# Split loading of the last expert-weight quad in each two-pair cycle, with its landing semaphores and wait counts

A Trainium2 kernel in raw Bass, reviewed for correctness before it was run.

## The reference

~~~python
import math
import jax, jax.numpy as jnp
from jax import lax
import numpy as np
D_MODEL = 1024
BATCH = 1
SEQ = 256
DEPTH = 1
ROPE_THETA = 10000.0
NORM_EPS = 1e-6
Q_BLOCK = 128
MLA_HEADS = 8
MLA_NOPE_DIM = 64
MLA_ROPE_DIM = 32
MLA_QK_DIM = MLA_NOPE_DIM + MLA_ROPE_DIM
MLA_V_DIM = 64
MLA_Q_LORA = 768
MLA_KV_LORA = 256
MLA_WIDTH = MLA_HEADS * MLA_V_DIM
DIFF_HEADS = 4
DIFF_HEAD_DIM = 64
DIFF_V_DIM = 2 * DIFF_HEAD_DIM
DIFF_WIDTH = DIFF_HEADS * DIFF_V_DIM
N_BRANCHES = 2
IN_WIDTH = MLA_Q_LORA + MLA_KV_LORA + MLA_ROPE_DIM + 3 * DIFF_WIDTH + N_BRANCHES * D_MODEL
N_EXPERTS = 32
TOP_K = 4
D_EXPERT = D_MODEL
SWIGLU_ALPHA = 1.702
SWIGLU_LIMIT = 7.0
kernel_name = 'hybrid_mla_diffattn_gated_moe'
def rms_norm(x, g):
    xf = x.astype(jnp.float32)
    y = xf * lax.rsqrt(jnp.mean(xf * xf, axis=-1, keepdims=True) + NORM_EPS)
    return (y * g.astype(jnp.float32)).astype(x.dtype)
def rope_tables(seq, dim):
    inv_freq = 1.0 / (ROPE_THETA ** (jnp.arange(0, dim, 2, dtype=jnp.float32) / dim))
    ang = jnp.arange(seq, dtype=jnp.float32)[:, None] * inv_freq[None, :]
    return jnp.cos(ang), jnp.sin(ang)
def apply_rope(x, cos, sin):
    xf = x.astype(jnp.float32)
    x1, x2 = jnp.split(xf, 2, axis=-1)
    c = cos[None, :, None, :]
    s = sin[None, :, None, :]
    return jnp.concatenate([x1 * c - x2 * s, x2 * c + x1 * s], axis=-1).astype(x.dtype)
def causal_block_attention(q, k, v, scale):
    b, s, h, dq = q.shape
    dv = v.shape[-1]
    nb = s // Q_BLOCK
    q_blocks = q.reshape(b, nb, Q_BLOCK, h, dq).transpose(1, 0, 2, 3, 4)
    key_pos = jnp.arange(s)
    def one_block(args):
        q_blk, blk = args
        sc = jnp.einsum('bqhd,bkhd->bhqk', q_blk, k, preferred_element_type=jnp.float32) * scale
        q_pos = blk * Q_BLOCK + jnp.arange(Q_BLOCK)
        mask = key_pos[None, :] <= q_pos[:, None]
        sc = jnp.where(mask[None, None], sc, -jnp.inf)
        p = jax.nn.softmax(sc, axis=-1)
        return jnp.einsum('bhqk,bkhd->bqhd', p.astype(v.dtype), v)
    out = lax.map(one_block, (q_blocks, jnp.arange(nb)))
    return out.transpose(1, 0, 2, 3, 4).reshape(b, s, h, dv)
def mla_branch(q_lat, kv_lat, k_pe, q_lat_norm, kv_lat_norm, w_uq, w_ukv, q_norm, k_norm, cos, sin):
    b, s, _ = q_lat.shape
    q = (rms_norm(q_lat, q_lat_norm) @ w_uq).reshape(b, s, MLA_HEADS, MLA_QK_DIM)
    kv = (rms_norm(kv_lat, kv_lat_norm) @ w_ukv).reshape(b, s, MLA_HEADS, MLA_NOPE_DIM + MLA_V_DIM)
    k_nope, v = kv[..., :MLA_NOPE_DIM], kv[..., MLA_NOPE_DIM:]
    k_pe = jnp.broadcast_to(k_pe[:, :, None, :], (b, s, MLA_HEADS, MLA_ROPE_DIM))
    k = jnp.concatenate([k_nope, k_pe], axis=-1)
    q = rms_norm(q, q_norm)
    k = rms_norm(k, k_norm)
    q = jnp.concatenate([q[..., :MLA_NOPE_DIM], apply_rope(q[..., MLA_NOPE_DIM:], cos, sin)], axis=-1)
    k = jnp.concatenate([k[..., :MLA_NOPE_DIM], apply_rope(k[..., MLA_NOPE_DIM:], cos, sin)], axis=-1)
    o = causal_block_attention(q, k, v, 1.0 / math.sqrt(MLA_QK_DIM))
    return o.reshape(b, s, MLA_WIDTH)
def diff_branch(q, k, v, q_norm, k_norm, lq1, lk1, lq2, lk2, subln, lambda_init, cos, sin):
    b, s, _ = q.shape
    q = rms_norm(q.reshape(b, s, 2 * DIFF_HEADS, DIFF_HEAD_DIM), q_norm)
    k = rms_norm(k.reshape(b, s, 2 * DIFF_HEADS, DIFF_HEAD_DIM), k_norm)
    q = apply_rope(q, cos, sin)
    k = apply_rope(k, cos, sin)
    v = jnp.repeat(v.reshape(b, s, DIFF_HEADS, DIFF_V_DIM), 2, axis=2)
    o = causal_block_attention(q, k, v, 1.0 / math.sqrt(DIFF_HEAD_DIM))
    o = o.reshape(b, s, DIFF_HEADS, 2, DIFF_V_DIM)
    lam = (jnp.exp(jnp.sum(lq1.astype(jnp.float32) * lk1.astype(jnp.float32)))
           - jnp.exp(jnp.sum(lq2.astype(jnp.float32) * lk2.astype(jnp.float32)))
           + lambda_init)
    o = o[..., 0, :] - lam.astype(o.dtype) * o[..., 1, :]
    o = rms_norm(o, subln) * (1.0 - lambda_init)
    return o.reshape(b, s, DIFF_WIDTH)
def moe_ffn(h, w_router, b_router, w1, b1, w2, b2):
    b, s, d = h.shape
    t = h.reshape(b * s, d)
    logits = (t @ w_router).astype(jnp.float32) + b_router.astype(jnp.float32)
    top_val, top_idx = lax.top_k(logits, TOP_K)
    top_w = jax.nn.softmax(top_val, axis=-1)
    gates = jnp.einsum('nk,nke->ne', top_w, jax.nn.one_hot(top_idx, N_EXPERTS, dtype=jnp.float32)).astype(h.dtype)
    out = jnp.zeros_like(t)
    for e in range(N_EXPERTS):
        u = t @ w1[e] + b1[e]
        glu = jnp.minimum(u[:, :D_EXPERT], SWIGLU_LIMIT)
        lin = jnp.clip(u[:, D_EXPERT:], -SWIGLU_LIMIT, SWIGLU_LIMIT)
        a = glu * jax.nn.sigmoid(SWIGLU_ALPHA * glu) * (lin + 1.0)
        out = out + gates[:, e:e + 1] * (a @ w2[e] + b2[e])
    return out.reshape(b, s, d)
def setup_inputs(seed: int = 0) -> dict:
    key = jax.random.key(seed)
    ks = jax.random.split(key, 32)
    f32 = jnp.float32
    def w(k, shape, fan_in):
        return jax.random.normal(k, shape, f32) * (fan_in ** -0.5)
    def gain(k, shape):
        return 1.0 + 0.01 * jax.random.normal(k, shape, f32)
    L = DEPTH
    return {
        'x': jax.random.normal(ks[0], (BATCH, SEQ, D_MODEL), f32),
        'attn_norm': gain(ks[1], (L, D_MODEL)),
        'w_in': w(ks[2], (L, D_MODEL, IN_WIDTH), D_MODEL),
        'mla_q_lat_norm': gain(ks[3], (L, MLA_Q_LORA)),
        'mla_kv_lat_norm': gain(ks[4], (L, MLA_KV_LORA)),
        'mla_w_uq': w(ks[5], (L, MLA_Q_LORA, MLA_HEADS * MLA_QK_DIM), MLA_Q_LORA),
        'mla_w_ukv': w(ks[6], (L, MLA_KV_LORA, MLA_HEADS * (MLA_NOPE_DIM + MLA_V_DIM)), MLA_KV_LORA),
        'mla_q_norm': gain(ks[7], (L, MLA_QK_DIM)),
        'mla_k_norm': gain(ks[8], (L, MLA_QK_DIM)),
        'diff_q_norm': gain(ks[9], (L, DIFF_HEAD_DIM)),
        'diff_k_norm': gain(ks[10], (L, DIFF_HEAD_DIM)),
        'diff_lambda_q1': 0.1 * jax.random.normal(ks[11], (L, DIFF_HEAD_DIM), f32),
        'diff_lambda_k1': 0.1 * jax.random.normal(ks[12], (L, DIFF_HEAD_DIM), f32),
        'diff_lambda_q2': 0.1 * jax.random.normal(ks[13], (L, DIFF_HEAD_DIM), f32),
        'diff_lambda_k2': 0.1 * jax.random.normal(ks[14], (L, DIFF_HEAD_DIM), f32),
        'diff_subln': gain(ks[15], (L, DIFF_V_DIM)),
        'w_branch_mla': w(ks[16], (L, MLA_WIDTH, D_MODEL), MLA_WIDTH),
        'w_branch_diff': w(ks[17], (L, DIFF_WIDTH, D_MODEL), DIFF_WIDTH),
        'w_out': w(ks[18], (L, D_MODEL, D_MODEL), D_MODEL),
        'ffn_norm': gain(ks[19], (L, D_MODEL)),
        'w_router': w(ks[20], (L, D_MODEL, N_EXPERTS), D_MODEL),
        'b_router': 0.01 * jax.random.normal(ks[21], (L, N_EXPERTS), f32),
        'w_mlp1': w(ks[22], (L, N_EXPERTS, D_MODEL, 2 * D_EXPERT), D_MODEL),
        'b_mlp1': 0.01 * jax.random.normal(ks[23], (L, N_EXPERTS, 2 * D_EXPERT), f32),
        'w_mlp2': w(ks[24], (L, N_EXPERTS, D_EXPERT, D_MODEL), D_EXPERT),
        'b_mlp2': 0.01 * jax.random.normal(ks[25], (L, N_EXPERTS, D_MODEL), f32),
    }
def reference(x, attn_norm, w_in, mla_q_lat_norm, mla_kv_lat_norm, mla_w_uq, mla_w_ukv,
              mla_q_norm, mla_k_norm, diff_q_norm, diff_k_norm, diff_lambda_q1, diff_lambda_k1,
              diff_lambda_q2, diff_lambda_k2, diff_subln, w_branch_mla, w_branch_diff, w_out,
              ffn_norm, w_router, b_router, w_mlp1, b_mlp1, w_mlp2, b_mlp2):
    s = x.shape[1]
    cos_mla, sin_mla = rope_tables(s, MLA_ROPE_DIM)
    cos_diff, sin_diff = rope_tables(s, DIFF_HEAD_DIM)
    split_points = list(np.cumsum([MLA_Q_LORA, MLA_KV_LORA, MLA_ROPE_DIM,
                                   DIFF_WIDTH, DIFF_WIDTH, DIFF_WIDTH, D_MODEL]))
    h = x
    for i in range(DEPTH):
        lambda_init = 0.8 - 0.6 * math.exp(-0.3 * i)
        xn = rms_norm(h, attn_norm[i])
        proj = xn @ w_in[i]
        q_lat, kv_lat, k_pe, dq, dk, dv, gate_a, gate_b = jnp.split(proj, split_points, axis=-1)
        o_a = mla_branch(q_lat, kv_lat, k_pe, mla_q_lat_norm[i], mla_kv_lat_norm[i], mla_w_uq[i],
                         mla_w_ukv[i], mla_q_norm[i], mla_k_norm[i], cos_mla, sin_mla)
        o_b = diff_branch(dq, dk, dv, diff_q_norm[i], diff_k_norm[i], diff_lambda_q1[i], diff_lambda_k1[i],
                          diff_lambda_q2[i], diff_lambda_k2[i], diff_subln[i], lambda_init, cos_diff, sin_diff)
        merged = (jax.nn.sigmoid(gate_a) * (o_a @ w_branch_mla[i])
                  + jax.nn.sigmoid(gate_b) * (o_b @ w_branch_diff[i]))
        h = h + merged @ w_out[i]
        h = h + moe_ffn(rms_norm(h, ffn_norm[i]), w_router[i], b_router[i],
                        w_mlp1[i], b_mlp1[i], w_mlp2[i], b_mlp2[i])
    return h
_drawn_inputs = setup_inputs
def setup_inputs(seed=0):
    import zlib
    import numpy as np
    out = dict(_drawn_inputs(seed))
    spreads = {}
    factors = {'mla_q_lat_norm': 8.0,
     'mla_kv_lat_norm': 4.33,
     'mla_q_norm': 8.0,
     'mla_k_norm': 3.612,
     'b_mlp1': 23.136,
     'b_mlp2': 79.861,
     'diff_q_norm': 8.0,
     'diff_k_norm': 8.0,
     'diff_lambda_k1': 3.49,
     'diff_lambda_q2': 3.69,
     'diff_lambda_k2': 5.262,
     'diff_subln': 8.0,
     'ffn_norm': 4.896,
     'b_router': 8.0}
    for name, (base, spread) in spreads.items():
        noise = np.random.default_rng([zlib.crc32(name.encode()), seed]).standard_normal(out[name].shape)
        drawn = base * np.exp(spread * noise) if base else spread * noise
        out[name] = __import__('jax').numpy.asarray(drawn.astype(out[name].dtype))
    for name, factor in factors.items():
        out[name] = (out[name] * factor).astype(out[name].dtype)
    return out
~~~

## The kernel before

This version passed the check below.

Parts that the change does not touch are left out, as marked.

~~~python
import math
from contextlib import ExitStack
import numpy as np
import concourse.bass as bass
from concourse import mybir
F32 = mybir.dt.float32
F32R = mybir.dt.float32r
I32 = mybir.dt.int32
ALU = mybir.AluOpType
ACT = mybir.ActivationFunctionType
AX = mybir.AxisListType
P = 128
SEQ, D = 256, 1024
NM = SEQ // P
KD = D // P
EPS = 1e-6
HA, NOPE, ROPE_A, VA = 8, 64, 32, 64
QK_A = NOPE + ROPE_A
Q_LORA, KV_LORA = 768, 256
KQ, KKV = Q_LORA // P, KV_LORA // P
HD, DD = 4, 64
SUB, DV = 2 * HD, 2 * DD
WA, WD = HA * VA, HD * DV
LAMBDA_INIT = 0.8 - 0.6 * math.exp(-0.3 * 0)
E, TOP_K, F = 32, 4, D
ALPHA, LIMIT = 1.702, 7.0
SLOTS = 64
ROUNDS = SEQ // SLOTS
PAIRS = E // 2
JOBS = ROUNDS * PAIRS
COLS = ROUNDS * E + 2
O_Q, O_KV = 0, Q_LORA
O_DQ = Q_LORA + KV_LORA + ROPE_A
O_DK, O_DV, O_GATE = O_DQ + WD, O_DQ + 2 * WD, O_DQ + 3 * WD
KVW = KV_LORA + ROPE_A
HALF = 512
RING, SLOT = 12, 2048
HEAD_RING = 8
BUFFERS = RING - 1 - HEAD_RING
HEAD_HOMES, HI_HOMES = (0, 1, 2, 3, 6, 7, 8, 9), (4, 5, 10)
DOUBLE, QUAD = 2 * SLOT, 4 * SLOT
EXTRA = 2
WIDE = RING // 2 + EXTRA
QUADS = WIDE // 2
ONCE = (46, 47, 59)
WIDE_FROM = 20
FRONT_PAIRS = 5
UP_HALVED = 7
QUARTER = HALF // 2
UNITS = ((0, 0), (1, 0), (0, 1), (1, 1), (2, 0), (2, 1), (3, 0), (3, 1))
Y_BANKS, SCATTER_BANKS = (4, 5, 6, 7), ((0, 1), (2, 3), (0, 1), (4, 5))
STORES = 6
WARM = 11
FIRST_PARTS, FIRST_BANKS = (range(2), range(2, 6), range(6, KD)), (6, 7, 5)
JOB_CHUNKS = 3 * KD // 2
CYCLE = 2 * JOB_CHUNKS
FRONT, LAST = FRONT_PAIRS * JOB_CHUNKS, (PAIRS - FRONT_PAIRS) // 2
assert CYCLE % WIDE == 0 and ONCE[2] == FRONT - 1 and FRONT_PAIRS + 2 * LAST + 1 == PAIRS
BIG = 1e30
QKA_ORDER = (0, 4, 1, 5, 2, 6, 3, 7)
SENTINEL = 3e38
FAR = 1024.0
# ... lines 63 to 74 left out
    return out
HEAD = head_chunks()
NHEAD = len(HEAD)
FREE_AT = NHEAD - 6, NHEAD - 4, NHEAD - 3, NHEAD - 2, NHEAD, NHEAD
HALF_FREE = {3: NHEAD - 5, 4: NHEAD - 4, 5: NHEAD - 3, 6: NHEAD - 1}
SPLIT = [n for n, c in enumerate(HEAD) if c[0] not in ("w_uq", "w_ukv")]
def ring_place(n):
    return n - NHEAD - sum(c < n - NHEAD for c in ONCE)
def slot_of(n):
    if n - NHEAD in ONCE:
        return WIDE + ONCE.index(n - NHEAD)
    return ring_place(n) % WIDE
HALVED = [n for n in range(NHEAD, NHEAD + FRONT)
          if n - NHEAD not in ONCE and (slot_of(n) in HALF_FREE and ring_place(n) < WIDE or WIDE <= ring_place(n) < WIDE + 4)]
def in_quad(n):
    return WIDE_FROM <= n - NHEAD and n - NHEAD not in ONCE and (n ^ 1) - NHEAD not in ONCE
def transfers(s, end):
    return sum(2 if n in HALVED else 0 if in_quad(n) and n % 2 else 1 for n in range(NHEAD, end) if slot_of(n) == s)
def lap_of(n):
    return transfers(slot_of(n), n + 1)
QUAD_0 = (slot_of(NHEAD + FRONT - 2) // 2 + 1) % QUADS
assert NHEAD % 2 == 0 and all(slot_of(n) % 2 == n % 2 for n in range(NHEAD, NHEAD + FRONT - 1) if n - NHEAD not in ONCE)
def first_laps(s):
    return transfers(s, NHEAD + FRONT)
def quad_slot(at):
    return 2 * ((QUAD_0 + at) % QUADS)
def quad_lap(at):
    return first_laps(quad_slot(at)) + (QUAD_0 + at) // QUADS + (1 if (QUAD_0 + at) % QUADS >= QUAD_0 else 0)
def end_slot(c):
    return quad_slot(c // 2) + c % 2
def end_lap(c):
    if c % 2 == 0:
        return quad_lap(c // 2) + JOB_CHUNKS // QUADS * LAST
    return first_laps(end_slot(c)) + sum(end_slot(i) == end_slot(c) for i in range(c + 1))
UP = [n for n, c in enumerate(HEAD) if c[0] in ("w_uq", "w_ukv")]
HEAD_AT = [P * sum(nk * cols for _, _, nk, _, cols in HEAD[:n]) for n in range(NHEAD)]
def chunk_index(matrix, k, c0):
    return next(n for n, (w, k0, nk, c, _) in enumerate(HEAD) if (w, c) == (matrix, c0) and k0 <= k < k0 + nk)
def build(nc, x, x_turned, g_turned, q_lat_norm, kv_lat_norm, b1, b2, head_w, expert_q, last_q, rows, out):
    ctx = ExitStack()
    with ctx:
        def sb(name, cols, dt=F32, parts=P):
            return ctx.enter_context(nc.sbuf_tensor(name, [parts, cols], dt))
        sems = {}
        def sem(name):
            if name not in sems:
                sems[name] = ctx.enter_context(nc.semaphore(name))
            return sems[name]
        with nc.sbuf_tensor("ring_s", [P, RING * SLOT], F32R) as ring_s, \
             nc.sbuf_tensor("feat_s", [P, KD * SEQ], F32R) as feat_s, \
             nc.sbuf_tensor("acc_0", [P, NM * D], F32), nc.sbuf_tensor("tok_s", [P, NM * D], F32R) as tok_s, \
             nc.sbuf_tensor("gate_s", [P, NM * 2 * D], F32R) as gate_s, \
             nc.sbuf_tensor("pool_s", [P, SLOT], F32R) as pool_s:
            pass
        ring = sb("ring", RING * SLOT)
        feat_r = sb("feat_r", KD * SEQ)
        acc_r = sb("acc_r", NM * D)
        tok_r = sb("tok_r", NM * D)
        gate_r = sb("gate_r", NM * 2 * D)
        pool_r = sb("pool_r", 2 * SLOT + NM * (2 * HA * QK_A + Q_LORA + KVW))
        latT_r, v_r = pool_r[:, 0:SLOT], pool_r[:, SLOT:2 * SLOT]
        lat_0 = 2 * SLOT + NM * 2 * HA * QK_A
        qka_r, lat_r = pool_r[:, 2 * SLOT:lat_0], pool_r[:, lat_0:]
        qkT_r = sb("qkT_r", 2 * HA * SEQ)
        late_r = sb("late_r", DOUBLE + 3 * HALF)
        soft_end = NM * 2 * WD + 6 * 3 * P
        qkd_r, soft_r = late_r[:, 0:NM * 2 * WD], late_r[:, NM * 2 * WD:soft_end]
        mask, scratch_m = late_r[:, soft_end:soft_end + 3 * P], late_r[:, soft_end + 3 * P:soft_end + 3 * P + 4 * DD]
        partial = late_r[:, DOUBLE + 3 * HALF - SEQ:]
        rows_sb = sb("rows_sb", sum(ROW_PARTS))
        cuts = [sum(ROW_PARTS[:i]) for i in range(len(ROW_PARTS) + 1)]
        tab, g_qkd, g_qka, lam_in, g_sub, b_rt, w_rt, g_ffn = (rows_sb[:, a:b] for a, b in zip(cuts, cuts[1:]))
        v3 = lambda t, a: t.rearrange("p (a b) -> p a b", a=a)
# ... lines 148 to 166 left out
        pick = g_sub.rearrange("p (e s) -> p e s", e=2)
        spare = pool_r[:, 2 * DOUBLE:2 * DOUBLE + 3 * NM * P]
        onehot = spare[:, 0:NM * P].rearrange("p (m e s) -> p m e s", m=NM, e=2)
        gated = spare[:, NM * P:2 * NM * P].rearrange("p (m e s) -> p m e s", m=NM, e=2)
        gatedT = spare[:, 2 * NM * P:]
        b2_end = pool_r[0:2 * E, 2 * DOUBLE + 3 * NM * P:2 * DOUBLE + 3 * NM * P + HALF // 2]
        b2_sb = lam_in[0:2 * E, :], b2_end
        xT = v3(feat_r[:, 0:KD * P], KD)
        glu, sig, lin = (late_r[:, DOUBLE + i * HALF:DOUBLE + (i + 1) * HALF] for i in range(3))
        act_out = lin
        aT = [v3(feat_r[:, KD * P + i * HALF:KD * P + (i + 1) * HALF], 4) for i in range(2)]
        y_sb = late_r[:, DOUBLE:DOUBLE + D]
        fold = sb("fold", E)
        ident, before, ones = sb("ident", P), sb("before", P), sb("ones", P)
# ... lines 181 to 201 left out
        bank = [ctx.enter_context(nc.psum_tensor(f"bank{i}", [P, HALF], F32)) for i in range(8)]
        landed = [sem(f"landed{s}") for s in range(WIDE + len(ONCE))]
        head_landed = [sem(f"head_landed{s}") for s in range(HEAD_RING)]
        ring_used = sem("ring_used")
        unit_landed = head_landed + [sem("last_landed")]
        HEADS_LANDED = 16 * (NHEAD // HEAD_RING)
        extra = [pool_r[:, 0:DOUBLE], pool_r[:, DOUBLE:2 * DOUBLE]]
        once = [gate_r[:], qkT_r[:], late_r[:, 0:DOUBLE]]
        def head_slot(n, cols=SLOT):
            s = HEAD_HOMES[n % HEAD_RING]
            return ring[:, s * SLOT:s * SLOT + cols]
        def slot(n):
            s = slot_of(n)
            if s < EXTRA:
                return extra[s]
            return ring[:, (s - EXTRA) * DOUBLE:(s - EXTRA + 1) * DOUBLE] if s < WIDE else once[s - WIDE]
        def split_views(n):
            _, _, nk, _, cols = HEAD[n]
# ... lines 220 to 224 left out
            return ring_s[:, hi:hi + nk * cols], lo
        def quad(at):
            q = (QUAD_0 + at) % QUADS
            return pool_r[:, 0:QUAD] if q == 0 else ring[:, (q - 1) * QUAD:q * QUAD]
        def load_expert_chunk(eng, n, c, pair):
            half = slice(c % 2 * DOUBLE, (c % 2 + 1) * DOUBLE)
            eng.dma_start(slot(n), expert_q[pair, c // 2, :, half]).then_inc(landed[slot_of(n)], 16)
        def weights_at(t):
            return (2 * t if t < HD else t + HD) % 4
# ... lines 234 to 241 left out
        def _(sp):
# ... lines 243 to 265 left out
            def load_half(n, a):
                pair, c = (n - NHEAD) // JOB_CHUNKS, (n - NHEAD) % JOB_CHUNKS
                part = slice(c % 2 * DOUBLE + a * SLOT, c % 2 * DOUBLE + (a + 1) * SLOT)
                sp.dma_start(slot(n)[:, a * SLOT:(a + 1) * SLOT], expert_q[pair, c // 2, :, part])\
                  .then_inc(landed[slot_of(n)], 16)
            firsts = [n for n in range(NHEAD, NHEAD + FRONT) if n - NHEAD not in ONCE]
            for n in firsts:
                place, s_ = ring_place(n), slot_of(n)
                if in_quad(n):
                    if n % 2 == 0:
                        pair, c = (n - NHEAD) // JOB_CHUNKS, (n - NHEAD) % JOB_CHUNKS
                        last = next(i for i in range(NHEAD, n) if i - NHEAD not in ONCE and ring_place(i) == place + 1 - WIDE)
                        sp.wait_ge(ring_used, last + 1)
                        home = pool_r[:, 0:QUAD] if s_ == 0 else ring[:, (s_ - EXTRA) * DOUBLE:(s_ - EXTRA) * DOUBLE + QUAD]
                        sp.dma_start(home, expert_q[pair, c // 2]).then_inc(landed[s_], 16)
                    continue
                if place >= WIDE:
                    before_n = next(i for i in range(NHEAD, n) if i - NHEAD not in ONCE and ring_place(i) == place - WIDE)
                    if n in HALVED:
                        sp.wait_ge(sem("half_used"), place - WIDE + 1)
                        load_half(n, 0)
                    sp.wait_ge(ring_used, before_n + 1)
                elif s_ == 0:
                    sp.wait_ge(sem("valued"), HD + HA)
                elif s_ == 1:
                    sp.wait_ge(sem("qka_turned"), HA)
                    sp.wait_ge(sem("o_turned"), 4)
                else:
                    if n in HALVED:
                        sp.wait_ge(ring_used, HALF_FREE[s_])
                        load_half(n, 0)
                    sp.wait_ge(ring_used, FREE_AT[s_ - EXTRA])
                if n in HALVED:
                    load_half(n, 1)
                else:
                    load_expert_chunk(sp, n, (n - NHEAD) % JOB_CHUNKS, (n - NHEAD) // JOB_CHUNKS)
            def load_pair(i, pair, cycle):
                for c in range(0, JOB_CHUNKS, 2):
                    at = (i * JOB_CHUNKS + c) // 2
                    sp.wait_ge(ring_used, CYCLE * cycle + NHEAD + FRONT + 2 * at + 1 - WIDE + 1)
                    sp.dma_start(quad(at), expert_q[pair, c // 2]).then_inc(landed[quad_slot(at)], 16)
            with sp.Fori(0, LAST) as j:
                for i in range(2):
                    load_pair(i, FRONT_PAIRS + 2 * j + i, j)
            def end_home(c):
                return quad(c // 2)[:, c % 2 * DOUBLE:(c % 2 + 1) * DOUBLE]
            for c in range(KD):
                sp.wait_ge(ring_used, NHEAD + FRONT + CYCLE * LAST + c - WIDE + 1)
                at = c % 2 * DOUBLE
                if c == UP_HALVED:
                    sp.dma_start(end_home(c)[:, 0:SLOT], expert_q[PAIRS - 1, c // 2, :, at:at + SLOT]).then_inc(sem("up_landed"), 16)
                    sp.dma_start(end_home(c)[:, SLOT:], expert_q[PAIRS - 1, c // 2, :, at + SLOT:at + DOUBLE])\
                      .then_inc(landed[end_slot(c)], 16)
                else:
                    sp.dma_start(end_home(c), expert_q[PAIRS - 1, c // 2, :, at:at + DOUBLE]).then_inc(landed[end_slot(c)], 16)
            for u, (q, part) in enumerate(UNITS):
                c = KD + u // 2
                home = end_home(c)[:, u % 2 * SLOT:(u % 2 + 1) * SLOT]
                if u % 2 == 0:
                    sp.wait_ge(ring_used, NHEAD + FRONT + CYCLE * LAST + c - WIDE + 1)
                if u < len(UNITS) - 1:
                    sp.dma_start(home, last_q[q, part]).then_inc(unit_landed[u], 16)
                else:
                    for a in range(2):
                        cols = slice(a * SLOT // 2, (a + 1) * SLOT // 2)
                        sp.dma_start(home[:, cols], last_q[q, part, :, cols]).then_inc(unit_landed[u + a], 16)
            sp.wait_ge(sem("counted"), 1)
            most = sp.value_load(fullest_i[0:1, 0:1], min_val=0, max_val=SEQ)
            for q, cols in ((1, slice(0, HALF)), (2, slice(HALF, HALF + QUARTER)), (3, slice(HALF + QUARTER, D))):
                for m in range(NM):
                    sp.wait_ge(sem("quarter_added"), NM * q + m + 1)
                    sp.dma_start(out[m * P:(m + 1) * P, cols], acc[:, m, cols]).then_inc(sem("stored"), 16)
            sp.wait_ge(sem("stored"), 16 * STORES)
            with sp.If(most > SLOTS):
                for c in range(KD, JOB_CHUNKS, 2):
                    sp.sem_inc(landed[end_slot(c)], 16)
                with sp.Fori(1, ROUNDS) as r:
                    with sp.If(most > r * SLOTS):
# ... lines 344 to 436 left out
        def _(pe):
            def turn(dst, src, rows=P):
                return pe.transpose(dst, src, ident[0:rows, 0:rows])
            def split_part(banks, n, ks, ms=range(NM)):
# ... lines 441 to 452 left out
                if ks[-1] == k0 + nk - 1 and ms[-1] == NM - 1:
                    mm.then_inc(ring_used, 1)
                elif ks[-1] == kmax - 1 and (name, HEAD[n][3]) == ("w_out", HALF):
                    mm.then_inc(sem("h_first"), 1)
            def split_product(banks, chunks):
# ... lines 458 to 469 left out
            def first_part(n, ks, hi_sem, hi_count, lo_sem, lo_count):
# ... lines 471 to 474 left out
                for left, right in ((0, hi), (1, hi), (0, lo)):
                    if left == 1:
                        pe.wait_ge(sem("x_lo"), ks[-1] + 1)
                    elif right is lo:
                        pe.wait_ge(sem(lo_sem), lo_count)
                    for k in ks:
# ... lines 481 to 507 left out
            HQ = HA * QK_A // 2
            def up_part(b, n, k, first, m, c, at, ends):
                hi, lo = (v3(v, HEAD[n][2]) for v in split_views(n))
                for left, right in ((0, hi), (0, lo), (1, hi)):
                    mm = pe.matmul(b, latT[left][:, k, m * P:(m + 1) * P], right[:, at, c],
                                   start=(first and left == 0 and right is hi), stop=(ends and left == 1),
                                   skip_group_check=True)
# ... lines 515 to 567 left out
            def values(t):
# ... lines 569 to 576 left out
                pe.matmul(b[:, 0:n], pT[:, 0:P], v_of(0), start=True, stop=True, skip_group_check=True)
                pe.matmul(b[:, n:2 * n], pT[:, P:2 * P], v_of(0), start=True, stop=False, skip_group_check=True)
                pe.matmul(b[:, n:2 * n], pT[:, 2 * P:3 * P], v_of(1), start=False, stop=True, skip_group_check=True)\
                  .then_inc(sem("valued"), 1)
            def gate_part(s, m, ks=(0, 1)):
# ... lines 582 to 586 left out
            HEADS = SUB + HA
# ... lines 588 to 627 left out
            for p_, i in enumerate(QKA_ORDER):
                if p_ in (4, 5):
                    pe.wait_ge(sem("headed"), HD - 5 + p_)
                elif p_ >= 6:
                    pe.wait_ge(sem("gates_copied"), p_ - 3)
                for a in range(2):
# ... lines 634 to 704 left out
            def first_gather(m, ks):
                for k in ks:
                    part = next(i for i, part in enumerate(FIRST_PARTS) if k in part)
                    at = k - FIRST_PARTS[part][0]
                    mm = pe.matmul(bank[FIRST_BANKS[part]][:, at * P:(at + 1) * P], t_sb[:, m, k * P:(k + 1) * P],
                                   onehot[:, m].rearrange("p e s -> p (e s)"),
                                   start=(m == 0 and at == 0), stop=(m == 1), skip_group_check=True)
                    if m == 1 and k == FIRST_PARTS[part][-1]:
                        mm.then_inc(sem("gathered"), 1)
            def start_u(f, j, start=True):
                pe.wait_ge(sem("pick_ready"), j + 1)
                for g in range(2):
                    q = slice((2 * g + f) * E, (2 * g + f + 1) * E)
                    pe.matmul(bank[2 * f + g][:], pick[q].rearrange("p e s -> p (e s)"), b1_sb[q, :],
                              start=start, stop=False, skip_group_check=True)
            split_part((bank[2], bank[3]), n + 2, range(KD // 2), (0,))
            split_part((bank[2], bank[3]), n + 3, range(KD // 2, KD - 2), (0,))
# ... lines 722 to 753 left out
            pe.wait_ge(sem("h_ready"), 4)
            pe.matmul(bank[3][:, 0:E], ones[:], chosen_v[:, 0], start=True, stop=False, skip_group_check=True)
            for a in range(2):
                pe.wait_ge(sem("h_ready"), 4 + a)
# ... lines 758 to 763 left out
            pe.wait_ge(sem("t_scaled"), 1)
            pe.wait_ge(sem("first_onehot"), 1)
            first_gather(0, (0, 1))
            logits(1)
            first_gather(0, range(2, 6))
            pe.wait_ge(sem("chosen"), NM)
            pe.matmul(bank[3][:, 0:E], before[:], chosen_v[:, 1], start=False, stop=True, skip_group_check=True)\
              .then_inc(sem("places"), 1)
            first_gather(0, range(6, KD))
            pe.wait_ge(sem("t_scaled"), NM)
            pe.wait_ge(sem("onehot_ready"), 1)
            first_gather(1, range(4))
            def count_tokens():
                for m in range(NM):
                    mm = pe.matmul(bank[3][:, 0:E], ones[:], chosen_v[:, m], start=(m == 0), stop=(m == 1),
                                   skip_group_check=True)
                mm.then_inc(sem("counts"), 1)
            def weights_turn():
                pe.wait_ge(sem("placed"), NM + 2 * NM * (ROUNDS - 1) + 1)
                for m in range(NM):
                    mm = turn(bank[2][0:2 * E, SEQ + m * P:SEQ + (m + 1) * P], weight_v[:, m, 0:2 * E])
                mm.then_inc(sem("weightT_steps"), 1)
            def gather(b0):
                for k in range(KD):
                    for m in range(NM):
                        mm = pe.matmul(bank[b0 + k // 4][:, (k % 4) * P:(k % 4 + 1) * P], t_sb[:, m, k * P:(k + 1) * P],
                                       onehot[:, m].rearrange("p e s -> p (e s)"),
                                       start=(m == 0), stop=(m == 1), skip_group_check=True)
                    if k % 4 == 3:
                        mm.then_inc(sem("gathered"), 1)
            def pair_arrive(i, cycle, c, end=False):
                if cycle is None:
                    n = NHEAD + i * JOB_CHUNKS + c
                    pe.wait_ge(landed[slot_of(n)], 16 * lap_of(n))
                    return slot(n)
                at = (i * JOB_CHUNKS + c) // 2
                if end:
                    pe.wait_ge(landed[end_slot(c)], 16 * end_lap(c))
                elif c % 2 == 0:
                    laps = JOB_CHUNKS // QUADS
                    pe.wait_ge(landed[quad_slot(at)], 16 * laps * cycle + 16 * quad_lap(at))
                return quad(at)[:, c % 2 * DOUBLE:(c % 2 + 1) * DOUBLE]
            def end_block(c):
                return quad(c // 2)[:, c % 2 * DOUBLE:(c % 2 + 1) * DOUBLE]
            def turn_act(half):
                for c in range(4):
                    mm = turn(bank[6 + half][:, c * P:(c + 1) * P], act_out[:, c * P:(c + 1) * P])
                mm.then_inc(sem(f"act_turned{half}"), 1)
            def scatter(h, j, second):
                pe.wait_ge(sem(f"y_copied{h}"), j + 1)
                if second:
                    pe.wait_ge(sem("b2_landed"), 32)
                for m in range(NM):
                    if second:
                        e = slice(h * E, (h + 1) * E)
                        for a, part in enumerate(b2_sb):
                            pe.matmul(bank[2 * h + m][:, a * HALF // 2:(a + 1) * HALF // 2], weightT[e, m * P:(m + 1) * P],
                                      part[e, :], start=(a == 0), stop=False, skip_group_check=True)
                    pe.matmul(bank[2 * h + m][:], gatedT[:, m * P:(m + 1) * P], y_sb[:, h * HALF:(h + 1) * HALF],
                              start=not second, stop=True, skip_group_check=True).then_inc(sem("scattered"), 1)
            def end_scatter(q, ms=range(NM)):
                pe.wait_ge(sem("quarter_copied"), q + 1)
                if q == 0:
                    pe.wait_ge(sem("gatedT_copied"), PAIRS)
                if q == 2:
                    pe.wait_ge(sem("quarter_added"), NM)
                for m in ms:
                    pe.matmul(bank[SCATTER_BANKS[q][m]][:, 0:QUARTER], gatedT[:, m * P:(m + 1) * P],
                              y_sb[:, q * QUARTER:(q + 1) * QUARTER], start=True, stop=True, skip_group_check=True)\
                      .then_inc(sem("quarter_scattered"), 1)
            def end_down(j):
                for u, (q, part) in enumerate(UNITS):
# ... lines 836 to 838 left out
                    for k in range(4):
                        if k == 0:
                            pe.wait_ge(unit_landed[u], HEADS_LANDED + 16)
                        elif k == 2 and u == len(UNITS) - 1:
                            pe.wait_ge(unit_landed[u + 1], 16)
                        for e in range(2):
# ... lines 845 to 847 left out
                    if u % 2:
                        mm.then_inc(ring_used, 1)
                    elif (q, part) == (0, 1):
                        mm.then_inc(sem("first_quarter"), 1)
                    if u == 1:
                        pe.wait_ge(sem("act_ready1"), j + 1)
                        turn_act(1)
                        gated_turn(j)
                    elif u == 3:
                        end_scatter(0)
                    elif u == 4:
                        end_scatter(1)
                    elif u == 6:
                        end_scatter(2, (0,))
                end_scatter(2, (1,))
# ... lines 863 to 868 left out
            def pair(i, cycle, first=False, second=False, ahead=True, end=False):
                j = i if cycle is None else FRONT_PAIRS + 2 * cycle + i
                if not ahead and not end:
                    pe.wait_ge(sem("onehot_ready"), j + 1)
                    pe.wait_ge(sem("aT_copied1"), j)
# ... lines 874 to 876 left out
                for f in range(2):
                    if f == 1:
                        if not first:
                            pe.wait_ge(sem("acc_added"), 4 * j)
                            start_u(1, j)
                    for k in range(KD):
                        if first and f == 0:
                            if k in (1, 4):
                                first_gather(1, range(4, 6) if k == 1 else range(6, KD))
                            if k in (0, 2, 6):
                                pe.wait_ge(sem("xT_copied"), (0, 2, 6).index(k) + 1)
                        elif f == 0 and k % 4 == 0:
                            pe.wait_ge(sem("xT_copied"), 2 * j + k // 4 + 2)
                        c = (f * KD + k) // 2
                        if end and c == UP_HALVED and k % 2 == 0:
                            pe.wait_ge(sem("up_landed"), 16)
                            two = end_block(c)
                        elif k % 2 == 0 or end and c == UP_HALVED:
                            two = pair_arrive(i, cycle, c, end)
                        w = two.rearrange("p (k e g n) -> p k e g n", k=2, e=2, g=2)[:, k % 2]
                        late = first
                        for g, b in enumerate((bank[2 * f], bank[2 * f + 1])):
                            for e in range(2):
                                mm = pe.matmul(b[e * SLOTS:(e + 1) * SLOTS, :], xT[:, k, e * SLOTS:(e + 1) * SLOTS],
                                               w[:, e, g, :], start=(late and k == 0), stop=(k == KD - 1),
                                               skip_group_check=True)
                        if k % 2:
                            mm.then_inc(ring_used, 1)
                        elif first and f == 0:
                            mm.then_inc(sem("half_used"), 1)
                        if late and k == (1 if f else 5):
                            pe.wait_ge(sem("b1_landed"), 16)
                            start_u(f, j, False)
                        if f == 1 and k == 5:
                            pe.wait_ge(sem("act_ready0"), j + 1)
                            turn_act(0)
                if end:
                    end_down(j)
                    return
                for c in range(4):
                    h = c // 2
                    if h == 0:
                        pe.wait_ge(sem(f"aT_copied{c}"), j + 1)
                    four = pair_arrive(i, cycle, 8 + c)
                    w = four.rearrange("p (k e n) -> p k e n", k=4, e=2)
                    for q in range(4):
                        k = 4 * (c % 2) + q
                        for e in range(2):
                            mm = pe.matmul(bank[4 + h][e * SLOTS:(e + 1) * SLOTS, :],
                                           aT[k // 4][:, k % 4, e * SLOTS:(e + 1) * SLOTS], w[:, q, e, :],
                                           start=(k == 0), stop=(k == KD - 1), skip_group_check=True)
                        if c == 2 and q == 3:
                            mm.then_inc(ring_used, 1)
                            pe.wait_ge(sem("gatedT_copied"), j + 1)
                            if ahead:
                                pe.wait_ge(sem("xT_copied"), 2 * j + 5)
                            if second:
                                pe.wait_ge(sem("weightT_steps"), 2)
                            scatter(0, j, second)
                    if c != 2:
                        mm.then_inc(ring_used, 1)
                    if c == 0:
                        pe.wait_ge(sem("act_ready1"), j + 1)
                        turn_act(1)
                        gated_turn(j)
                        if first:
                            count_tokens()
                        if second:
                            weights_turn()
                        if ahead:
                            pe.wait_ge(sem("onehot_ready"), j + 2)
                            gather(0)
                if ahead:
                    pe.wait_ge(sem("acc_added"), 4 * j + 2)
                    start_u(0, j + 1)
                if first:
                    pe.wait_ge(sem("counted"), 1)
                scatter(1, j, second)
            pair(0, None, first=True)
            for i in range(1, FRONT_PAIRS):
                pair(i, None, second=(i == FRONT_PAIRS - 1))
            with pe.Fori(0, LAST) as j:
                pair(0, j)
                pair(1, j)
            pair(0, LAST, ahead=False, end=True)
            most = pe.value_load(fullest_i[0:1, 0:1], min_val=0, max_val=SEQ)
            with pe.If(most > SLOTS):
                pe.sem_inc(sem("scattered"), 2 * NM)
                pe.wait_ge(sem("quarter_added"), 4 * NM)
                with pe.Fori(1, ROUNDS) as r:
                    with pe.If(most > r * SLOTS):
                        with pe.Fori(0, PAIRS // 2) as j:
                            pair(1, r * (PAIRS // 2) + j - (FRONT_PAIRS + 1) // 2, ahead=False)
                            pair(0, r * (PAIRS // 2) + j - FRONT_PAIRS // 2, ahead=False)
        @block.scalar
        def _(act):
# ... lines 973 to 979 left out
            def chunk_hi(n, halves=1):
                if n:
                    act.wait_ge(head_landed[n % HEAD_RING], 16 * (n // HEAD_RING + 1))
                if n == NHEAD - 2:
                    act.wait_ge(sem("merged_turned"), 2 * NM)
                elif n >= BUFFERS:
                    act.wait_ge(ring_used, (n if n < NHEAD - 2 else n - 2 + BUFFERS) - BUFFERS + 1)
                _, _, nk, _, cols = HEAD[n]
# ... lines 988 to 1055 left out
            def qkd_square(h, m):
                at = slice((2 * h + m) * WD, (2 * h + m + 1) * WD)
                act.wait_ge(sem("unit_copied"), 14 if h else 8)
                act.activation(tok_r[:, at], qkd[:, m, h * SUB:(h + 1) * SUB].rearrange("p a b -> p (a b)"), ACT.Square)\
                   .then_inc(sem("qkd_squared"), 1)
            def qkd_root(h, m):
# ... lines 1062 to 1120 left out
            HEADS = SUB + HA
# ... lines 1122 to 1204 left out
            act.wait_ge(sem("scores"), SUB + HA)
            load_expert_chunk(act, NHEAD + ONCE[1], ONCE[1] % JOB_CHUNKS, ONCE[1] // JOB_CHUNKS)
            act.wait_ge(sem("valued"), HD + HA)
            act.wait_ge(sem("o_turned"), 2)
            load_expert_chunk(act, NHEAD + ONCE[2], ONCE[2] % JOB_CHUNKS, ONCE[2] // JOB_CHUNKS)
            split_hi(22)
            act.wait_ge(sem("gates_copied"), 8)
# ... lines 1212 to 1223 left out
            act.wait_ge(sem("merged_ready"), 2 * NM)
            load_expert_chunk(act, NHEAD + ONCE[0], ONCE[0] % JOB_CHUNKS, ONCE[0] // JOB_CHUNKS)
            split_hi(26)
            split_hi(27, 2)
# ... lines 1228 to 1275 left out
            for m in range(NM):
                act.wait_ge(sem("top_negated"), m + 1)
                act.activation(expd_v[:, m], logit_v[:, m, 0:E], ACT.Exp, bias=negtop[:, m:m + 1]).then_inc(sem("router_exped"), 1)
            def pair(j, first=False, second=False, end=False):
                for f in range(2):
                    act.wait_ge(sem(f"glu_ready{f}"), j + 1)
                    act.activation(sig, glu, ACT.Sigmoid, scale=ALPHA).then_inc(sem(f"sig_ready{f}"), 1)
                    act.wait_ge(sem(f"act_turned{f}"), j + 1)
                    act.wait_ge(ring_used, JOB_CHUNKS * j + NHEAD)
                    act.copy(aT[f], v3(bank[6 + f][:], 4)).then_inc(sem(f"aT_copied{f}"), 1)
                act.wait_ge(sem("gated_turned"), j + 1)
                if not first:
                    act.wait_ge(sem("scattered"), 4 * j)
                if second:
                    act.wait_ge(sem("weightT_steps"), 1)
                act.copy(gatedT, bank[2][:, 0:SEQ]).then_inc(sem("gatedT_copied"), 1)
                if second:
                    act.copy(weightT[:], bank[2][0:2 * E, SEQ:]).then_inc(sem("weightT_steps"), 1)
                if end:
                    for q in range(4):
                        if q == 0:
                            act.wait_ge(sem("first_quarter"), 1)
                        else:
                            act.wait_ge(ring_used, JOB_CHUNKS * j + NHEAD + KD + 1 + q)
                        act.copy(y_sb[:, q * QUARTER:(q + 1) * QUARTER], bank[Y_BANKS[q]][:, 0:QUARTER])\
                           .then_inc(sem("quarter_copied"), 1)
                    return
                act.wait_ge(ring_used, JOB_CHUNKS * j + NHEAD + 10)
                act.copy(y_sb[:, 0:HALF], bank[4][:]).then_inc(sem("y_copied0"), 1)
            pair(0, first=True)
# ... lines 1306 to 1320 left out
        def _(dve):
# ... lines 1322 to 1636 left out
            def picks(j):
                return dve.tensor_copy(pick, spread(eye[:, bass.ds(2 * j, 2)]))
            def pair(j, first=False, ahead=True, again=False, end=False):
                if again:
                    xT_copy(j, 6)
# ... lines 1642 to 1652 left out
                for f in range(2):
                    dve.wait_ge(ring_used, JOB_CHUNKS * j + NHEAD + KD // 2 * (f + 1))
                    if f == 1:
                        dve.wait_ge(sem("act_turned0"), j + 1)
# ... lines 1657 to 1680 left out
                for i in range(2 * NM):
                    h, m = i // NM, i % NM
                    if i == 2:
                        dve.wait_ge(ring_used, JOB_CHUNKS * j + NHEAD + JOB_CHUNKS)
                        dve.tensor_copy(y_sb[:, HALF:], bank[5][:]).then_inc(sem("y_copied1"), 1)
                    dve.wait_ge(sem("scattered"), 4 * j + i + 1)
# ... lines 1687 to 1712 left out
TABLES = 5 + 17
ROW_PARTS = (NM * (ROPE_A + DD), 2 * DD, 2 * QK_A, 4 * DD, DV, E, KD * E, KD)
# ... lines 1715 to 1744 left out
def kernel(**inputs):
# ... lines 1746 to 1761 left out
    args = [nc.dram_tensor(f"in_{name}", value.shape, F32, kind="ExternalInput").ap() for name, value in laid.items()]
    out = nc.dram_tensor("out_h", [SEQ, D], F32, kind="ExternalOutput").ap()
# ... lines 1764 to 1767 left out
~~~

## The change

The steady loop streams expert weights as quads of two chunks each, and the tensor engine starts on a quad only once all of it has landed. This version sends the last quad of every cycle as two transfers, so that chunk 10 of the second pair can be multiplied while chunk 11 is still arriving. The first half signals the odd slot's otherwise idle `landed` semaphore and the second half keeps the even slot's. `split_lap`, `end_lap` and the `again` flag carry the new counts through the loop, the final pair and the overflow rounds.

~~~diff
--- before.py
+++ after.py
@@ -101,12 +101,16 @@
 def quad_lap(at):
     return first_laps(quad_slot(at)) + (QUAD_0 + at) // QUADS + (1 if (QUAD_0 + at) % QUADS >= QUAD_0 else 0)
 def end_slot(c):
     return quad_slot(c // 2) + c % 2
+SPLIT_AT = (2 * JOB_CHUNKS - 2) // 2
+def split_lap():
+    return first_laps(quad_slot(SPLIT_AT) + 1) + 1
 def end_lap(c):
     if c % 2 == 0:
         return quad_lap(c // 2) + JOB_CHUNKS // QUADS * LAST
-    return first_laps(end_slot(c)) + sum(end_slot(i) == end_slot(c) for i in range(c + 1))
+    splits = LAST if end_slot(c) == quad_slot(SPLIT_AT) + 1 else 0
+    return first_laps(end_slot(c)) + splits + sum(end_slot(i) == end_slot(c) for i in range(c + 1))
 UP = [n for n, c in enumerate(HEAD) if c[0] in ("w_uq", "w_ukv")]
 HEAD_AT = [P * sum(nk * cols for _, _, nk, _, cols in HEAD[:n]) for n in range(NHEAD)]
 def chunk_index(matrix, k, c0):
     return next(n for n, (w, k0, nk, c, _) in enumerate(HEAD) if (w, c) == (matrix, c0) and k0 <= k < k0 + nk)
@@ -302,9 +306,13 @@
             def load_pair(i, pair, cycle):
                 for c in range(0, JOB_CHUNKS, 2):
                     at = (i * JOB_CHUNKS + c) // 2
                     sp.wait_ge(ring_used, CYCLE * cycle + NHEAD + FRONT + 2 * at + 1 - WIDE + 1)
-                    sp.dma_start(quad(at), expert_q[pair, c // 2]).then_inc(landed[quad_slot(at)], 16)
+                    if at == SPLIT_AT:
+                        sp.dma_start(quad(at)[:, 0:DOUBLE], expert_q[pair, c // 2, :, 0:DOUBLE]).then_inc(landed[quad_slot(at) + 1], 16)
+                        sp.dma_start(quad(at)[:, DOUBLE:], expert_q[pair, c // 2, :, DOUBLE:]).then_inc(landed[quad_slot(at)], 16)
+                    else:
+                        sp.dma_start(quad(at), expert_q[pair, c // 2]).then_inc(landed[quad_slot(at)], 16)
             with sp.Fori(0, LAST) as j:
                 for i in range(2):
                     load_pair(i, FRONT_PAIRS + 2 * j + i, j)
             def end_home(c):
@@ -790,17 +798,19 @@
                                        onehot[:, m].rearrange("p e s -> p (e s)"),
                                        start=(m == 0), stop=(m == 1), skip_group_check=True)
                     if k % 4 == 3:
                         mm.then_inc(sem("gathered"), 1)
-            def pair_arrive(i, cycle, c, end=False):
+            def pair_arrive(i, cycle, c, end=False, again=False):
                 if cycle is None:
                     n = NHEAD + i * JOB_CHUNKS + c
                     pe.wait_ge(landed[slot_of(n)], 16 * lap_of(n))
                     return slot(n)
                 at = (i * JOB_CHUNKS + c) // 2
                 if end:
                     pe.wait_ge(landed[end_slot(c)], 16 * end_lap(c))
-                elif c % 2 == 0:
+                elif at == SPLIT_AT and c % 2 == 0:
+                    pe.wait_ge(landed[quad_slot(at) + 1], 16 * cycle + 16 * (split_lap() + (1 if again else 0)))
+                elif c % 2 == 0 or at == SPLIT_AT:
                     laps = JOB_CHUNKS // QUADS
                     pe.wait_ge(landed[quad_slot(at)], 16 * laps * cycle + 16 * quad_lap(at))
                 return quad(at)[:, c % 2 * DOUBLE:(c % 2 + 1) * DOUBLE]
             def end_block(c):
@@ -916,9 +926,9 @@
                 for c in range(4):
                     h = c // 2
                     if h == 0:
                         pe.wait_ge(sem(f"aT_copied{c}"), j + 1)
-                    four = pair_arrive(i, cycle, 8 + c)
+                    four = pair_arrive(i, cycle, 8 + c, again=not ahead)
                     w = four.rearrange("p (k e n) -> p k e n", k=4, e=2)
                     for q in range(4):
                         k = 4 * (c % 2) + q
                         for e in range(2):
~~~

## The check

The check is the build for the chip, then a run in the instruction-level simulator with its race detector on. The run must end, and the outputs must be finite and agree with the reference within bounds. The ways it can end:

A. it passes
B. a data race: two accesses to the same memory (SBUF, PSUM or DRAM) that nothing orders, a PSUM bank conflict among them
C. a semaphore race: a wait that different increments can meet, or an increment or clear that is not ordered with a wait and can change what the wait sees
D. deadlock or hang: instructions wait on each other for ever, whether the build finds the cycle, the simulator stops, or the run times out
E. NaN or inf turns up in an output or on the way
F. wrong values: finite, but they differ from the reference by more than the check allows
G. a read of memory that was never written or still holds another tile's data, or an access out of bounds
H. the build refuses the kernel: no space, an operand or instruction that the hardware rules do not allow, or a check of the builder such as low-precision accumulation
I. the chip stops the program with an error

## The review, before the run

**Geometry.** `WIDE` is 8, `QUADS` 4, `JOB_CHUNKS` 12, `FRONT` 60 and `LAST` 5. Chunk 58 has ring place 56, slot 0, so `QUAD_0` is 1. `SPLIT_AT` is 11 and `quad_slot(11)` is 0. The split quad is `pool_r[:, 0:QUAD]`, with its first half on `landed[1]` and its second on `landed[0]`.

**Counts on `landed[1]`: right.**
- The front gives 1 + 2 + 1 = 4 transfers, since later odd quad chunks add none.
- `split_lap()` is 5, and cycle j waits for 16·(j+5).
- After five cycles the count is 9, and the second half of end chunk 7 makes 10. `end_lap(7)` = 4 + 5 + 1 agrees.
- The first overflow pair has cycle 5 and waits for 16·(5+6) = 16·11, which agrees through `again`.

**Counts on `landed[0]`: right.**
- The front gives 9, and each cycle adds three (at = 3, 7, 11).
- `quad_lap(11)` is 12, and cycle 4 waits for 16·(12+12) = 16·24.
- End chunk 6 makes 25, as `end_lap(6)` says.

**Memory.** The split load waits until chunk 15 of its cycle is used, so both halves of quad 7 are free. The halves do not overlap, and the DRAM slices match those in `load_expert_chunk`. In the next cycle, at = 3 waits for chunk 23, so nothing is overwritten early. The matmuls, shapes, banks and numerics are unchanged.

**Ordering of increments against waits inside the loop: safe.** A reload of slot 0 in the steady loop is issued only after both chunks of its previous quad are used. By then the tensor engine has passed both waits.

**Ordering at the change to the end pair: not safe.** The end loads go chunk by chunk and wait for `NHEAD + FRONT + CYCLE * LAST + c - WIDE + 1`. For c = 6 that is NHEAD + 179.

The last steady pair is pair 14, chunks 168 to 179. `ring_used` reaches NHEAD + 179 when chunk 178 has been used, which is its c = 10. That increment is issued under `if c == 2 and q == 3`, before `scatter(0, j, second)` and before `pair_arrive` for chunk 11.

Before the change, the use of chunk 10 proved that the whole quad had landed, because its wait was on `landed[0]`. Now chunk 10 waits only on `landed[1]`. The second half may still be in flight, and the wait `landed[0] >= 16*24` for chunk 11 has not yet been reached.

At that point the sync engine may issue end chunk 6, which also does `.then_inc(landed[end_slot(c)], 16)` on `landed[0]`. So:
- `landed[0]` stands at 16·23, with two transfers outstanding against it;
- the wait for 16·24 can be met by the second half, by end chunk 6, or by a mixture of engine increments from both;
- nothing orders chunk 6's increment after the wait.

Both transfers leave from the sync queue, but that does not help. The Trainium skill, "DMA: Bandwidth & Descriptors", says that completion is not FIFO per issuing engine, and that two DMAs in flight on one semaphore can satisfy a wait before the earlier one has fully landed.

In likely timing, chunks 0 to 5 are queued in between and the values come out right. A detector that works from ordering rather than arrival should still object. The rest of the kernel avoids this pattern: `up_landed` and `last_landed` exist to keep such halves apart.

Putting the first half on `landed[0]` and the second on `landed[1]` would be sound. End chunk 6 would then follow the wait on `landed[0]`, and end chunk 7 needs NHEAD + 180, which follows the wait on `landed[1]`.

**Deadlock.** Every wait has enough increments, and the first-half wait depends only on a transfer that has already been issued.

**Least trusted place.** The wait on `landed[0]` for chunk 11 in cycle 4, against end chunk 6's increment. The main doubt is whether the detector treats completions on one queue as ordered.

A 0.21, B 0.05, C 0.67, D 0.02, E 0.01, F 0.01, G 0.01, H 0.01, I 0.01

Forecast: C.

## The result

The version failed with a semaphore race.

~~~text
SemaphoreRace: SP (I-342) increments semaphore 100:landed0 from 384 to 400 and is not ordered after PE (I-3057)'s wait for it >= 384, which can be met by SP (I-326) (incremented it to 384) and also by this update: on hardware the wait may pass after either.
~~~

## The repair

A later version passed the same check. Against the failing version:

~~~diff
--- before.py
+++ after.py
@@ -302,20 +302,20 @@
                 if n in HALVED:
                     load_half(n, 1)
                 else:
                     load_expert_chunk(sp, n, (n - NHEAD) % JOB_CHUNKS, (n - NHEAD) // JOB_CHUNKS)
             def load_pair(i, pair, cycle):
                 for c in range(0, JOB_CHUNKS, 2):
                     at = (i * JOB_CHUNKS + c) // 2
                     sp.wait_ge(ring_used, CYCLE * cycle + NHEAD + FRONT + 2 * at + 1 - WIDE + 1)
                     if at == SPLIT_AT:
-                        sp.dma_start(quad(at)[:, 0:DOUBLE], expert_q[pair, c // 2, :, 0:DOUBLE]).then_inc(landed[quad_slot(at) + 1], 16)
-                        sp.dma_start(quad(at)[:, DOUBLE:], expert_q[pair, c // 2, :, DOUBLE:]).then_inc(landed[quad_slot(at)], 16)
+                        sp.dma_start(quad(at)[:, 0:DOUBLE], expert_q[pair, c // 2, :, 0:DOUBLE]).then_inc(landed[quad_slot(at)], 16)
+                        sp.dma_start(quad(at)[:, DOUBLE:], expert_q[pair, c // 2, :, DOUBLE:]).then_inc(landed[quad_slot(at) + 1], 16)
                     else:
                         sp.dma_start(quad(at), expert_q[pair, c // 2]).then_inc(landed[quad_slot(at)], 16)
             with sp.Fori(0, LAST) as j:
                 for i in range(2):
                     load_pair(i, FRONT_PAIRS + 2 * j + i, j)
             def end_home(c):
                 return quad(c // 2)[:, c % 2 * DOUBLE:(c % 2 + 1) * DOUBLE]
             for c in range(KD):
                 sp.wait_ge(ring_used, NHEAD + FRONT + CYCLE * LAST + c - WIDE + 1)
@@ -801,21 +801,21 @@
                         mm.then_inc(sem("gathered"), 1)
             def pair_arrive(i, cycle, c, end=False, again=False):
                 if cycle is None:
                     n = NHEAD + i * JOB_CHUNKS + c
                     pe.wait_ge(landed[slot_of(n)], 16 * lap_of(n))
                     return slot(n)
                 at = (i * JOB_CHUNKS + c) // 2
                 if end:
                     pe.wait_ge(landed[end_slot(c)], 16 * end_lap(c))
-                elif at == SPLIT_AT and c % 2 == 0:
+                elif at == SPLIT_AT and c % 2:
                     pe.wait_ge(landed[quad_slot(at) + 1], 16 * cycle + 16 * (split_lap() + (1 if again else 0)))
-                elif c % 2 == 0 or at == SPLIT_AT:
+                elif c % 2 == 0:
                     laps = JOB_CHUNKS // QUADS
                     pe.wait_ge(landed[quad_slot(at)], 16 * laps * cycle + 16 * quad_lap(at))
                 return quad(at)[:, c % 2 * DOUBLE:(c % 2 + 1) * DOUBLE]
             def end_block(c):
                 return quad(c // 2)[:, c % 2 * DOUBLE:(c % 2 + 1) * DOUBLE]
             def turn_act(half):
                 for c in range(4):
                     mm = turn(bank[6 + half][:, c * P:(c + 1) * P], act_out[:, c * P:(c + 1) * P])
                 mm.then_inc(sem(f"act_turned{half}"), 1)
~~~

## Which parts matter

Each of these was run through the same check:

- only the part of the repair at lines 311 to 312 (from `sp.dma_start(quad(at)[:, 0:DOUBLE], expert_q[pair, c // 2, :, 0:DOUBLE`) of the failing version: passed the check
- only the part of the repair at lines 810 to 812 (from `elif at == SPLIT_AT and c % 2 == 0:`) of the failing version: passed the check

## Why

The fault lies between the `landed` semaphore chosen for the second half of the split quad and the wait that gates end chunk 6.

**What the lines do.** For `at == SPLIT_AT`, which is 11, the quad slot is 0. The first half increments `landed[quad_slot(at) + 1]`, which is `landed[1]`, and the second half increments `landed[0]`. In `pair_arrive`, chunk 10 waits on `landed[1]` and chunk 11 on `landed[0]`. The same `landed[0]` is raised by end chunk 6, through `landed[end_slot(c)]`.

**Order of events, last trip (cycle 4).**
1. Chunk 10 passes its wait on `landed[1]`. Its last matmul raises `ring_used` to NHEAD + 179, under `if c == 2 and q == 3:`.
2. The sync engine's wait for c = 6 is NHEAD + 60 + 24·5 + 6 − 8 + 1 = NHEAD + 179, so it may issue end chunk 6.
3. Later in its own program, after `scatter(0, j, second)`, the tensor engine reaches chunk 11's wait: 16·3·4 + 16·12 = 384.

Nothing places step 3 before end chunk 6's increment. The second half takes `landed0` to 384 and end chunk 6 takes it to 400. Those are the numbers in the message, so I-326 is the second half and I-342 is end chunk 6.

Earlier trips are safe. The next load on slot 0 is at = 3, and its wait asks for all 24 chunks of the previous cycle to be used. The end loads, by contrast, are gated chunk by chunk. Before the change, chunk 10's wait was on `landed[0]` for the whole quad, so its use came after that wait.

**The repair.** It exchanges the two semaphores on both sides. Chunk 10 now waits on `landed[0]`, so its use, and with it end chunk 6, follows that wait. Chunk 11 waits on `landed[1]`. The next increment there is end chunk 7, which needs NHEAD + 180 and so follows chunk 11. Each chunk also waits on the semaphore its own half raises. This cures the race.

**The parts.** Each part alone passed.
- Waits only (lines 810 to 812): the wait on `landed[0]` moves ahead of chunk 10's use, so the reported race is ordered away. But `landed[0]` is still raised by the second half, so chunk 10 reads the first half before its own signal has been waited for.
- Loads only (lines 311 to 312): the wait on `landed[0]` stays at chunk 11, after chunk 10's use, so step 3 is still unordered with end chunk 6. Chunk 10 waits on `landed[1]`, now raised by the second half, and again reads the first half before its own signal has been waited for.

Both crossed versions passed with that read in them. This fits a checker that lets the signal of a later transfer on the sync queue stand for an earlier one. In the loads-only version the 384 would then already be established when chunk 10 passes its wait. The page "DMA: Bandwidth & Descriptors" of the Trainium skill says that completion is not FIFO per issuing engine, but also that an engine's semaphore increment lands only after every earlier write from that SDMA engine.

**Not settled.** The checker's exact rule is not shown, in particular why queue order did not excuse I-326 and I-342. `SPLIT_AT`, `split_lap`, `end_lap` and `again` are untouched by the repair. Their counts for the loop and the end pair agree with the message and with the passing run.

## On a chip

It could do harm on a chip: by the Trainium skill's "DMA: Bandwidth & Descriptors", two transfers in flight on one semaphore can together meet a wait before the earlier has landed, so chunk 11 could be multiplied with stale weights. By the code, end chunks 0 to 5 are issued between the two transfers, so some DMA engine would have to lag several transfers behind another; how likely that is has not been measured, and no chip run is shown.

## The review in hindsight

The review was right in letter, semaphore, value and instruction pair. The deciding step was to work out c = 6 as NHEAD + 179, and to see that this count is reached at chunk 10's use, "before `scatter(0, j, second)` and before `pair_arrive` for chunk 11". It also checked the in-loop reload separately and found it ordered, which left the change to the end pair as the one weak place.

Its stated doubt, whether the detector treats completions on one queue as ordered, was reasonable. Queue order did not save this version, yet the passing partial versions suggest that queue order counts for something in the checker.

There is one small gap. The proposed fix, "Putting the first half on `landed[0]` and the second on `landed[1]`", names only the increments. The waits in `pair_arrive` are to be exchanged with them if each chunk is to wait on the signal of its own half: with the loads alone changed, chunk 10 would wait on the second half's signal while reading the first half. The review's next sentence takes the moved waits for granted without saying so.

## What to carry to other kernels

When one transfer is split in two so that its first half can be used sooner, look for every later load that was gated by the use of that first half: that use no longer proves that the second half has landed. For each semaphore, find the next increment after every wait and check that its gate lies behind that wait, or that it cannot meet the wait in place of an earlier increment, above all where a loop hands over to a tail with a finer gate. When swapping semaphores, change the increments and the waits together and check that each read waits on the signal of its own bytes. A passing check alone does not show this, since both crossed versions here passed.
